# A change to a kernel

A Trainium2 kernel in raw Bass. Each change is traced through the code before it is run; then its result is given, and at the end why.

## The inputs

From the reference program:

~~~python
D_MODEL = 1024
BATCH = 1
SEQ = 1024
DEPTH = 2
DEC_BATCH = 8
DEC_SEQ = 16
PAST_LEN = 512
CHUNK = 64
N_MIXERS = 2
N_A = (DEPTH + 1) // 2
N_B = DEPTH // 2
A_HEADS = 16
A_KV_HEADS = 4
A_HEAD_DIM = D_MODEL // A_HEADS
A_GROUP = A_HEADS // A_KV_HEADS
IDX_HEADS = 8
IDX_DIM = 64
TOPK_MAX = 256
Q_BLOCK = 128
A_SPLITS = [A_HEADS * A_HEAD_DIM, A_KV_HEADS * A_HEAD_DIM, A_KV_HEADS * A_HEAD_DIM,
            IDX_HEADS * IDX_DIM, IDX_DIM, IDX_HEADS]
A_IN = sum(A_SPLITS)
GLA_HEADS = 4
GLA_DK = D_MODEL // 2 // GLA_HEADS
GLA_DV = D_MODEL // GLA_HEADS
GLA_RANK = 16
GLA_TAU = 16.0
GLA_CHUNK = 64
B_SPLITS = [GLA_HEADS * GLA_DK, GLA_HEADS * GLA_DK, GLA_HEADS * GLA_DV, D_MODEL, GLA_RANK]
B_IN = sum(B_SPLITS)
D_FF = 4 * D_MODEL
EPS = 1e-6
kernel_name = 'dsa_gla_streaming_encoder_step'
_drawn_inputs = setup_inputs
def setup_inputs(seed: int = 0) -> dict:
    key = jax.random.key(seed)
    ks = jax.random.split(key, 20)
    f32 = jnp.float32
    nrm = lambda k, shp, s: jax.random.normal(k, shp, f32) * s
    return {
        'x_prompt': nrm(ks[0], (BATCH, SEQ, D_MODEL), 1.0),
        'x_sample': nrm(ks[1], (DEC_BATCH, DEC_SEQ, D_MODEL), 1.0),
        'cache_k': nrm(ks[2], (N_A, DEC_BATCH, PAST_LEN, A_KV_HEADS, A_HEAD_DIM), 1.0),
        'cache_v': nrm(ks[3], (N_A, DEC_BATCH, PAST_LEN, A_KV_HEADS, A_HEAD_DIM), 1.0),
        'cache_kidx': nrm(ks[4], (N_A, DEC_BATCH, PAST_LEN, IDX_DIM), 1.0),
        'state_gla': nrm(ks[5], (N_B, DEC_BATCH, GLA_HEADS, GLA_DK, GLA_DV), 1.0),
        'norm_mix': 1.0 + nrm(ks[6], (DEPTH, D_MODEL), 0.01),
        'norm_ffn': 1.0 + nrm(ks[7], (DEPTH, D_MODEL), 0.01),
        'norm_final': 1.0 + nrm(ks[8], (D_MODEL,), 0.01),
        'a_w_in': nrm(ks[9], (N_A, D_MODEL, A_IN), D_MODEL ** -0.5),
        'a_w_o': nrm(ks[10], (N_A, A_HEADS * A_HEAD_DIM, D_MODEL), (A_HEADS * A_HEAD_DIM) ** -0.5),
        'b_w_in': nrm(ks[11], (N_B, D_MODEL, B_IN), D_MODEL ** -0.5),
        'b_w_a2': nrm(ks[12], (N_B, GLA_RANK, GLA_HEADS * GLA_DK), GLA_RANK ** -0.5),
        'b_b_a': nrm(ks[13], (N_B, GLA_HEADS * GLA_DK), 0.1),
        'b_norm': 1.0 + nrm(ks[14], (N_B, GLA_DV), 0.01),
        'b_w_o': nrm(ks[15], (N_B, GLA_HEADS * GLA_DV, D_MODEL), (GLA_HEADS * GLA_DV) ** -0.5),
        'ffn_w_up': nrm(ks[16], (DEPTH, D_MODEL, D_FF), D_MODEL ** -0.5),
        'ffn_w_down': nrm(ks[17], (DEPTH, D_FF, D_MODEL), D_FF ** -0.5),
    }
def setup_inputs(seed=0):
    import zlib
    import numpy as np
    out = dict(_drawn_inputs(seed))
    spreads = {}
    factors = {}
    for name, (base, spread) in spreads.items():
        noise = np.random.default_rng([zlib.crc32(name.encode()), seed]).standard_normal(out[name].shape)
        drawn = base * np.exp(spread * noise) if base else spread * noise
        out[name] = __import__('jax').numpy.asarray(drawn.astype(out[name].dtype))
    for name, factor in factors.items():
        out[name] = (out[name] * factor).astype(out[name].dtype)
    return out
~~~

## The kernel

This version passes the check below. Parts that the changes do not touch are left out, as marked.

~~~python
from contextlib import ExitStack
import numpy as np
import concourse.bass as bass
from concourse import mybir
F32 = mybir.dt.float32
F32R = mybir.dt.float32r
U32 = mybir.dt.uint32
BF16 = mybir.dt.bfloat16
F16 = mybir.dt.float16
ACT = mybir.ActivationFunctionType
ALU = mybir.AluOpType
AX = mybir.AxisListType
P = 128
D = 1024
KB = D // P
SEQ, DEC_B, DEC_T, PAST = 1024, 8, 16, 512
NT_P = SEQ // P
NT = NT_P + 1
TOK = NT * P
# ... lines 20 to 22 left out
HEADS, KVH, HD = 16, 4, 64
# ... lines 24 to 27 left out
GH, DK, DV, RANK = 4, 128, 256, 16
# ... lines 29 to 31 left out
CW = 256
# ... lines 33 to 40 left out
class Block:
# ... lines 42 to 51 left out
    def sb(self, name, shape, dt=F32):
        return self.ctx.enter_context(self.nc.sbuf_tensor(f"{self.name}_{name}", shape, dt))
    def ps(self, name, shape, dt=F32):
        return self.ctx.enter_context(self.nc.psum_tensor(f"{self.name}_{name}", shape, dt))
    def sem(self, name):
        self.sems.append(self.nc.alloc_semaphore(f"{self.name}_{name}"))
        return self.sems[-1]
class Shared:
    def __init__(self, nc, ctx, name, ident, weights=True):
        def sb(what, shape, dt=F32):
            return ctx.enter_context(nc.sbuf_tensor(f"{name}_{what}", shape, dt))
        self.ident, self.sb = ident, sb
# ... lines 64 to 67 left out
        sb = self.sb
        self.raw = sb("w_raw", [P, 2, KB, CW])
        self.whi, self.wlo = sb("w_hi", [P, 2, KB, CW], F32R), sb("w_lo", [P, 2, KB, CW], F32R)
class TokenStage:
# ... lines 72 to 81 left out
            self.psT = banks if banks is not None else b.ps(tag + "psT", [P, 2, 512])
# ... lines 83 to 124 left out
        for half in range(2):
# ... lines 126 to 154 left out
        for half in range(2):
# ... lines 156 to 160 left out
    def pe_transpose(self, e, t):
# ... lines 162 to 165 left out
        src = self.u[:, t % 2, :] if self.normed else self.tile(t)
        for half in range(2):
# ... lines 168 to 183 left out
class Gemm:
# ... lines 185 to 251 left out
    def sp_load_w(self, sp, ci):
        if ci > len(self.chunks) or (ci == len(self.chunks) and self.next_w is None):
            return
        src = self.next_w if ci == len(self.chunks) else self.chunks[ci]["w"]
# ... lines 256 to 276 left out
    def sp_load_res(self, sp, u):
        if self.residual is not None:
            if u["i"] >= self.NB:
                sp.wait_ge(self.unit_out, u["i"] - self.NB + 1)
            c0 = u["c"] * CW
# ... lines 282 to 286 left out
        for dst, view in u["stores"]:
# ... lines 288 to 340 left out
    def dve_evacuate(self, dve, u):
        self.wait_unit(dve, u)
        i, m, n, s = u["i"], u["m"], u["n"], u["i"] % self.NB
        src = self.acc[0:m, i % self.NA, 0:n]
# ... lines 345 to 364 left out
            st = TokenStage(b, sh, src_dram=src_dram, gamma=gamma, banks=b.ps("psT", [P, 4, 512]))
# ... lines 366 to 490 left out
def mlp_phase(nc, name, sh, h, w_up, w_down, next_gamma, next_w=None, y=None):
# ... lines 492 to 495 left out
    with Block(nc, name) as b:
# ... lines 497 to 519 left out
        with nc.Block() as block:
# ... lines 521 to 582 left out
            def _(pe):
                w_up_s, w_dn_s = (up_hi, up_lo), (dn_hi, dn_lo)
                x_s, hid_s = (sh.xhi, sh.xlo), (hid_hi, hid_lo)
                def body(i, first, last):
# ... lines 587 to 601 left out
                    for v in range(DU):
                        t, half = v // 2, v % 2
# ... lines 604 to 622 left out
            def _(dve):
                def body(i, first, last):
# ... lines 625 to 634 left out
                    for v in range(DU):
                        t, half = v // 2, v % 2
# ... lines 637 to 660 left out
class Choice:
# ... lines 662 to 668 left out
    def dve_round(self, dve, t):
# ... lines 670 to 677 left out
        if self.done[t] == ROUNDS:
            dve.wait_ge(self.replaced, self.rounds)
            dve.tensor_scalar(sc, sc, CUT, NEG, ALU.is_gt, ALU.mult).then_inc(self.bias_done, 1)
# ... lines 681 to 727 left out
class Found:
# ... lines 729 to 740 left out
    def dve_part(self, dve, i, part):
        t = SEARCHED[i]
        L = (t + 1) * P
# ... lines 744 to 765 left out
        else:
            self.step(dve.scalar_tensor_tensor(sc, sc, at, rank, ALU.is_lt, ALU.max))
            self.wait(dve)
            dve.tensor_scalar(sc, sc, NEG, None, ALU.mult).then_inc(self.bias_done, 1)
def project_and_score_phase(nc, name, sh, chunks, slot0, qiT, wt, ki_out, score, cache_ki, ki_new, same_frame, s_bias, found):
    L_S, PB, CR = PAST + DEC_T, PAST // P, 3
    PAD = (-TOPK_S) % 8
    S_ROUNDS = (TOPK_S + PAD) // 8
    with Block(nc, name) as b:
# ... lines 775 to 889 left out
        with nc.Block() as block:
            @block.sync
            def _(sp):
# ... lines 893 to 904 left out
                sp.dma_start(w_raw[:, :, :], wt[0:SEQ, :].rearrange("(t p) c -> p t c", p=P)).then_inc(w_loaded, 16)
# ... lines 906 to 916 left out
                for hh in range(IH):
                    sp.dma_start(qi_s[:, :, hh, :],
                                 qiT[hh * ID:(hh + 1) * ID, SEQ:TOK].rearrange("d (b t) -> d b t", t=DEC_T)).then_inc(qi_in, 16)
# ... lines 920 to 923 left out
                sp.dma_start(ident_of[:, :], same_frame[0][:, 0, 0:DEC_T]).then_inc(ws_in, 16)
# ... lines 925 to 957 left out
            def _(pe):
# ... lines 959 to 972 left out
                for kind, t, ih in plan:
                    if kind == "unit":
                        gm.pe_unit(pe, t)
                    elif kind == "index":
                        if ih == 0:
                            pe.wait_ge(q_lo_done, NUMBER[t] + 1)
                        dst = take_slot((kind, t, ih))
                        L = (t + 1) * P
# ... lines 981 to 987 left out
                    elif kind == "s_new":
                        pe.wait_ge(nki_in, 16)
                        dst = take_slot((kind, t, ih))
                        pe.transpose(dst[0:ID, 0, 0:P], nki[:, :], sh.ident[:, :]).then_inc(dots_done, 1)
                    elif kind == "s_turn":
                        pe.wait_ge(cki_in[t % CR], 16 * (t // CR + 1))
                        dst = take_slot((kind, t, ih))
# ... lines 995 to 997 left out
                    elif kind == "s_dots":
# ... lines 999 to 1001 left out
                        dst = take_slot((kind, t, ih))
# ... lines 1003 to 1016 left out
            def _(act):
                def q_hi(x):
# ... lines 1019 to 1021 left out
                    act.activation(q_split[:, x % 2, :, :], q_in[:, x % 2, :, :], ACT.Copy).then_inc(q_hi_done, 1)
                for u in gm.units[:FIRST]:
                    gm.act_evacuate(act, u)
                for r in range(2):
                    act.wait_ge(turned, r + 1)
                    act.activation(ki_hi[:, r * 512:(r + 1) * 512], slot[:, r, 0, :], ACT.Copy).then_inc(ki_hi_done, 1)
# ... lines 1028 to 1039 left out
                for kind, t, ih in plan:
# ... lines 1041 to 1051 left out
                    src = slot[:, n % 2, :, :]
                    if kind == "index":
                        L = (t + 1) * P
                        dst = take_ring((kind, t, ih))
                        act.activation(pieces(dst[:, 0:L], L), pieces(src, L), ACT.Relu, scale=ID ** -0.5).then_inc(relu_done, 1)
                        if ih == IH - 1 and NUMBER[t] + 2 < len(CHOICE):
                            q_hi(NUMBER[t] + 2)
                    elif kind == "s_new":
                        act.activation(nkiT[:, :], src[0:ID, 0, 0:P], ACT.Copy).then_inc(relu_done, 1)
                    elif kind == "s_turn":
                        if t >= 2:
                            act.wait_ge(dots_done, slot_no["s_dots", t - 2, 0] + 1)
                        act.activation(ckiT[:, t % 2, :], src[0:ID, 0, :], ACT.Copy).then_inc(relu_done, 1)
                    elif kind == "s_dots":
                        dst = take_ring((kind, t, ih))
# ... lines 1067 to 1069 left out
            def _(dve):
                se.dve_begin(dve)
                dve.wait_ge(w_loaded, 16)
                dve.tensor_scalar(w[:, :, :], w_raw[:, :, :], IH ** -0.5, None, ALU.mult).then_inc(w_done, 1)
# ... lines 1074 to 1080 left out
                for kind, t, x in plan:
                    if kind == "s_new":
                        dve.wait_ge(ws_in, 16 * (IH + 1))
                        dve.tensor_scalar(ws[:, :], ws_raw[:, :], IH ** -0.5, None, ALU.mult).then_inc(ws_done, 1)
                        dve.wait_ge(ws_done, 1)
                        dve.wait_ge(sel_zero, 1)
                        dve.tensor_tensor(sel[:, :].rearrange("p (s n) -> p s n", s=DEC_B)[:, :, 0:DEC_T],
                                          ident_of[:, :].unsqueeze(1).broadcast_to([P, DEC_B, DEC_T]),
                                          ws[:, :].unsqueeze(2).broadcast_to([P, DEC_B, DEC_T]), ALU.mult).then_inc(sel_done, 1)
# ... lines 1090 to 1093 left out
                    elif kind == "s_round":
# ... lines 1095 to 1102 left out
                        if t == S_ROUNDS - 1:
                            dve.wait_ge(s_replaced, S_ROUNDS)
                            dve.tensor_scalar(s_bias[:, :], s_score[:, 0:L_S], CUT, NEG, ALU.is_gt, ALU.mult).then_inc(s_bias_done, 1)
                    elif kind == "index":
                        rn = ring_no[kind, t, x]
                        sc, L = ch.scores(t), (t + 1) * P
                        dve.wait_ge(relu_done, slot_no[kind, t, x] + 1)
                        if x == 0:
                            dve.tensor_scalar(sc, rl[:, rn % RR, 0:L], w[:, t, 0:1], None, ALU.mult).then_inc(scored, 1)
                        else:
                            dve.wait_ge(scored, n)
                            dve.scalar_tensor_tensor(sc, rl[:, rn % RR, 0:L], w[:, t, x:x + 1], sc, ALU.mult, ALU.add)\
                                .then_inc(scored, 1)
                        n += 1
                        if x == IH - 1:
                            dve.wait_ge(scored, n)
                            dve.memset(sc[0:CHUNK, L - CHUNK:L], FILL).then_inc(filled, 1)
                    elif kind == "probe":
                        se.dve_step(dve, t)
                    elif kind == "round":
# ... lines 1123 to 1126 left out
def attention_phase(nc, name, ident, qT, k_out, v_out, score, cache_k, cache_v, k_new, v_new, s_bias, rows_table, o, found, begun):
    SAMPLE = NT_P
    ORDER = [SAMPLE, 7, 6, 5, 4, 1, 3, 0, 2]
    PROMPT = [t for t in ORDER if t != SAMPLE]
    GH4 = HEADS // KVH
    PAIRS, PB, L_S = KVH // 2, PAST // P, PAST + DEC_T
    assert DEC_B * PAIRS == HEADS
    SR = 3
    N = NT * HEADS
    tile_at = lambda n: ORDER[n // HEADS]
    start_of = {t: HEADS * i for i, t in enumerate(ORDER)}
# ... lines 1138 to 1143 stand in the diff
        if n + 1 < N and tile_at(n + 1) == SAMPLE:
            key_bank[n + 1] = banks
            banks += 1
        if n in PREP:
            prep_bank[PREP[n]] = banks
            banks += 1
        if n >= 2:
            nb = -(-length(n - 2) // (4 * P))
# ... lines 1152 to 1157 stand in the diff
    STORES = lambda t: PAIRS * 2 * GH4 if t == SAMPLE else 1
    def stored_before(i):
        return 16 * sum(STORES(ORDER[j]) for j in range(i % 2, i, 2))
    left = [t for t in CHOICE if t not in SEARCHED for _ in range(ROUNDS - begun.get(t, 0))]
    late = [t for t in CHOICE if t in left]
    PARTS = {}
    for i, t in enumerate(SEARCHED):
        for part in range(Found.PARTS):
            PARTS[(1, 2, 4, 7, 10)[part] if i == 0 else HEADS + 2 * part] = (i, part)
    rounds_at = []
    for n in range(N):
        now = [left.pop(0)] if left and n >= 3 and n not in PARTS else []
        assert not left or n < start_of[left[0]] - 1
        rounds_at.append(now)
    assert not left
    with Block(nc, name) as b:
        ch, fo = Choice(b, score, begun), Found(b, score, found)
        kin = b.sb("k_in", [P, NT_P, KVH, HD])
        twice = b.sb("k_twice", [P, 2, KVH, 2, HD])
        vin = b.sb("v_in", [P, NT_P, KVH * HD])
# ... lines 1178 to 1184 stand in the diff
        rows_raw, rows_of = b.sb("rows_raw", [P, DEC_B, P]), b.sb("rows_of", [P, DEC_B, P], BF16)
# ... lines 1186 to 1198 stand in the diff
        ck_in, cv_in = ([b.sem(f"{what}_in{i}") for i in range(SR)] for what in ("ck", "cv"))
        q_hi_done, q_lo_done = b.sem("q_hi_done"), b.sem("q_lo_done")
        qs_done, k_doubled, k_lo_done, new_v_in = b.sem("qs_done"), b.sem("k_doubled"), b.sem("k_lo_done"), b.sem("new_v_in")
# ... lines 1202 to 1207 stand in the diff
            @block.sync
            def _(sp):
                def load_q(x):
                    t = PROMPT[x]
                    if x >= 2:
                        sp.wait_ge(q_hi_done, x - 1)
                        sp.wait_ge(q_lo_done, x - 1)
                    for r in range(2):
                        sp.dma_start(q_in[r * HD:(r + 1) * HD, x % 2, :, :],
                                     qT[:, t * P:(t + 1) * P].rearrange("(h d) n -> d h n", d=HD))\
                            .then_inc(q_loaded[x % 2], 16)
                def load_stream(s):
                    last = start_of[SAMPLE] + (s - SR + 1) * PAIRS - 1
                    if s >= SR:
                        sp.wait_ge(turned, key_bank[last] + 1)
                    sp.dma_start(ck[:, s % SR, :, :], cache_k[s].rearrange("(k p) c -> p k c", p=P)).then_inc(ck_in[s % SR], 16)
                    if s >= SR:
                        sp.wait_ge(pv_done, last + 1)
                    sp.dma_start(cv[:, s % SR, :, :], cache_v[s].rearrange("(k p) c -> p k c", p=P)).then_inc(cv_in[s % SR], 16)
                sp.dma_start(rows_raw[:, :, :], rows_table).then_inc(rows_in, 16)
                sp.dma_start(nk[:, :], k_new).then_inc(new_in, 16)
                for v in range(KVH):
                    sp.dma_start(q_new[(v % 2) * HD:(v % 2 + 1) * HD, v // 2, :, :],
                                 qT[v * GH4 * HD:(v + 1) * GH4 * HD, SEQ:TOK].rearrange("(g d) n -> d g n", d=HD))\
                        .then_inc(qs_in, 16)
                load_stream(0)
                sp.dma_start(nv[:, :, :], v_new.rearrange("(b t) c -> t b c", t=DEC_T)).then_inc(new_v_in, 16)
# ... lines 1235 to 1243 left out
                sp.dma_start(vin[:, :, :], v_out.rearrange("(t p) c -> p t c", p=P)).then_inc(v_loaded, 16)
                load_stream(6)
                load_stream(7)
                for i, t in enumerate(ORDER):
                    if t != SAMPLE and prompt_no[t] + 2 < NT_P:
                        load_q(prompt_no[t] + 2)
                    sp.wait_ge(o_done, outs(KVH * (i + 1)))
                    if t != SAMPLE:
                        sp.dma_start(o[t * P:(t + 1) * P, :], ot[:, i % 2, :]).then_inc(o_stored[i % 2], 16)
                        continue
                    rows = o[SEQ:TOK, :].rearrange("(s t) (a c) -> a t s c", t=DEC_T, a=PAIRS)
                    for r in range(2):
                        for g in range(GH4):
                            p0, c0 = r * HD + g * DEC_T, (r * GH4 + g) * HD
                            tile = ot[p0:p0 + DEC_T, i % 2, :].rearrange("p (s a d) -> p s a d", a=PAIRS, d=HD)
                            for a in range(PAIRS):
                                sp.dma_start(rows[a][:, :, c0:c0 + HD], tile[:, :, a, :]).then_inc(o_stored[i % 2], 16)
# ... lines 1261 to 1263 left out
            def _(pool):
# ... lines 1265 to 1278 left out
                for x in range(NT_P):
                    pool.wait_ge(q_hi_done, x + 1)
                    pool.tensor_tensor(q_split[HD:P, x % 2, :, :], q_in[HD:P, x % 2, :, :],
                                       q_split[HD:P, x % 2, :, :].bitcast(F32), ALU.subtract).then_inc(q_lo_done, 1)
            @block.tensor
            def _(pe):
                def bank_free(i):
                    if i >= 2:
                        pe.wait_ge(turned_out, i - 1)
# ... lines 1288 to 1290 left out
                for pair in range(PAIRS):
                    mm = pe.transpose(psT[:, 0, pair * P:(pair + 1) * P], nk[:, pair * P:(pair + 1) * P], ident[:, :])
                mm.then_inc(turned, 1)
                def turn_prompt_keys(r):
# ... lines 1295 to 1297 left out
                    for v in range(KVH):
                        mm = pe.transpose(psT[:, i % 2, v * P:(v + 1) * P], twice[:, r % 2, v, :, :].rearrange("p r d -> p (r d)"), ident[:, :])
                    mm.then_inc(turned, 1)
                def turn_keys(n):
                    (s, pair), i = stream(n), key_bank[n]
                    bank_free(i)
                    pe.wait_ge(ck_in[s % SR], 16 * (s // SR + 1))
                    for k in range(PB):
                        mm = pe.transpose(psT[:, i % 2, k * P:(k + 1) * P], ck[:, s % SR, k, pair * P:(pair + 1) * P],
                                          ident[:, :])
                    mm.then_inc(turned, 1)
                def logits(n):
                    t, L, hd = tile_at(n), length(n), n % HEADS
                    if n >= 2:
                        pe.wait_ge(masked, n - 1)
                    if t == SAMPLE:
                        s, pair = stream(n)
                        pe.wait_ge(turned_out, key_bank[n] + 1)
                        if n == 0:
                            pe.wait_ge(qs_done, 2 * PAIRS)
                            pe.wait_ge(rows_done, 1)
                        H = L // 2
                        for j in range(2):
                            pe.matmul(slot[:, n % 2, j, 0:H], rows_of[:, s, :], s_bias[:, j * H:(j + 1) * H], start=True, stop=False)
                        for j, c0, rhs in ((0, 0, ckT[:, n % 2, 0:H]), (1, 0, ckT[:, n % 2, H:PAST]),
                                           (1, PAST - H, nkT[:, pair, s * DEC_T:(s + 1) * DEC_T])):
# ... lines 1324 to 1331 stand in the diff
                        for j in range(k):
                            cols = slice(j * L // k, (j + 1) * L // k)
                            for y, keys in enumerate((k_hi, k_lo)):
                                mm = pe.matmul(slot[:, n % 2, j, 0:L // k], q_split[:, x % 2, hd, :],
                                               keys[:, hd // GH4, cols], start=(y == 0), stop=(y == 1))
                    mm.then_inc(qk_done, 1)
                def turn(n):
                    pe.wait_ge(exp_done, n + 1)
                    for x, i in enumerate(bank_of[n]):
                        bank_free(i)
                        for j, c0 in enumerate(range(4 * x * P, min(4 * (x + 1) * P, length(n)), P)):
# ... lines 1343 to 1372 stand in the diff
                        turn_prompt_keys(PREP[n])
                    if 0 <= n < N:
# ... lines 1375 to 1382 stand in the diff
                    act.wait_ge(q_loaded[x % 2], 32 * (x // 2 + 1))
                    if x >= 2:
                        act.wait_ge(qk_done, start_of[PROMPT[x - 2]] + HEADS)
                    act.activation(q_split[:, x % 2, :, :], q_in[:, x % 2, :, :], ACT.Copy).then_inc(q_hi_done, 1)
                act.wait_ge(rows_in, 16)
                act.activation(rows_of[:, :, :], rows_raw[:, :, :], ACT.Copy).then_inc(rows_done, 1)
                act.wait_ge(turned, 1)
                act.activation(nkT[:, :, :], psT[:, 0, 0:PAIRS * P].rearrange("p (a n) -> p a n", n=P), ACT.Copy)\
                    .then_inc(turned_out, 1)
                act.wait_ge(qs_in, 16 * KVH)
                act.wait_ge(qs_zero, 1)
                for r in range(2):
                    for pair in range(PAIRS):
                        half = slice(r * HD, (r + 1) * HD)
                        act.activation(q_s[half, pair, :, half].rearrange("p b (g t) -> p g b t", t=DEC_T),
                                       q_new[half, pair, :, :].rearrange("p g (b t) -> p g b t", t=DEC_T), ACT.Copy)\
                            .then_inc(qs_done, 1)
                def prompt_keys_hi(r):
                    i = prep_bank[r]
                    act.wait_ge(turned, i + 1)
                    act.activation(k_hi[:, :, r * P:(r + 1) * P], psT[:, i % 2, :].rearrange("p (v n) -> p v n", v=KVH),
                                   ACT.Copy).then_inc(turned_out, 1)
                def keys_out(n):
                    i = key_bank[n]
                    act.wait_ge(turned, i + 1)
                    if n >= 2:
                        act.wait_ge(qk_done, n - 1)
                    act.activation(ckT[:, n % 2, :], psT[:, i % 2, :], ACT.Copy).then_inc(turned_out, 1)
# ... lines 1411 to 1424 stand in the diff
                        prompt_keys_hi(PREP[n])
                    if n == 9:
# ... lines 1427 to 1434 stand in the diff
                        if n >= 4 * GH4:
                            act.wait_ge(rden_done, n // GH4 - 3)
                        x = lg[:, n % LR, 0:L]
                        act.activation(x, x, ACT.Exp, bias=nm[:, n % 4:n % 4 + 1], scale=-1.0,
                                       accum_out=den[:, n // GH4 % 4, n % GH4:n % GH4 + 1]).then_inc(exp_done, 1)
                        if n % HEADS == HEADS - 1 and t != SAMPLE and prompt_no[t] + 2 < NT_P:
                            q_hi(prompt_no[t] + 2)
            @block.vector
            def _(dve):
                def prompt_keys_lo(r):
                    i, cols = prep_bank[r], slice(r * P, (r + 1) * P)
                    dve.wait_ge(turned_out, i + 1)
                    dve.tensor_tensor(k_lo[:, :, cols], psT[:, i % 2, :].rearrange("p (v n) -> p v n", v=KVH),
                                      k_hi[:, :, cols].bitcast(F32), ALU.subtract).then_inc(k_lo_done, 1)
                def finish(g):
                    i, x = g // KVH, g % KVH
# ... lines 1451 to 1469 stand in the diff
                            prompt_keys_lo(PREP[n])
                        dve.wait_ge(qk_done, n + 1)
                        if n == start_of[t] and (t < T0 or t == SAMPLE):
                            dve.wait_ge(opened, 2 + T0)
                        if n == start_of[t] and t in SEARCHED:
                            dve.wait_ge(fo.bias_done, SEARCHED.index(t) + 1)
                        if n == start_of[t] and t in late:
                            dve.wait_ge(ch.bias_done, late.index(t) + 1)
                        if n >= LR:
                            dve.wait_ge(turned, bank_of[n - LR][-1] + 1)
                            dve.wait_ge(exp_done, n - LR + 1)
                        bias = open_[:, t, 0:L] if t < T0 else ch.scores(t) if t != SAMPLE else None
                        bias = none[:, :].unsqueeze(1).broadcast_to([P, 2, L // 2]) if t == SAMPLE else pieces(bias, L)
                        dve.tensor_tensor_reduce(pieces(lg[:, n % LR, 0:L], L), pieces(slot[:, n % 2, :, :], L),
                                                 bias, -1.0, -FILL, ALU.add, ALU.min,
                                                 nm[:, n % 4:n % 4 + 1]).then_inc(masked, 1)
                        if n in PARTS:
# ... lines 1487 to 1494 stand in the diff
        for x in range(P // DEC_T):
            for f in range(DEC_T):
                m[0, x * DEC_T + f, s, s * DEC_T + f] = 1.0
                m[1, s * DEC_T + f, s, x * DEC_T + f] = 1.0
    return m
def project_and_level_phase(nc, name, sh, chunks, slot0, qT, kT, aT, w_a2, b_a, masks, starts, ends, A_d, qe_d, kdT_d):
# ... lines 1501 to 1503 left out
    with Block(nc, name) as b:
# ... lines 1505 to 1511 left out
        X, A = b.sb("X", [P, XR, HW]), b.sb("A", [P, 2, HW])
        e_b, d_end, e_end = b.sb("e_b", [P, HW]), b.sb("d_end", [P, HW]), b.sb("e_end", [P, HW])
        qe, kd, kdT = b.sb("qe", [P, 2, HW]), b.sb("kd", [P, HW]), b.sb("kdT", [P, 2, HW])
        G = b.ps("G", [P, 2, 512])
        zp, tp = b.ps("z", [P, 512]), b.ps("tp", [P, 512])
# ... lines 1517 to 1568 left out
        with nc.Block() as block:
            @block.sync
            def _(sp):
# ... lines 1572 to 1588 left out
                sp.dma_start(start[:, :, :], starts.rearrange("(a r) n -> a r n", a=1).broadcast_to([P, 2, HW])).then_inc(const_in, 16)
                sp.dma_start(mask[:, :, :], masks.rearrange("l s t -> s l t")).then_inc(const_in, 16)
                load(1)
                for kind, x, *_ in plan:
# ... lines 1593 to 1596 left out
                    elif kind == "store":
                        i, rows = x % 2, slice(x * P, (x + 1) * P)
                        sp.wait_ge(g_out, last_g[x] + 1)
                        sp.dma_start(A_d[rows, :], A[:, i, :]).then_inc(A_stored[i], 16)
                        sp.wait_ge(qe_done, x + 1)
                        sp.dma_start(qe_d[rows, :], qe[:, i, :]).then_inc(qe_stored[i], 16)
                        sp.wait_ge(kdT_done, x + 1)
                        sp.dma_start(kdT_d[rows, :], kdT[:, i, :]).then_inc(kdT_stored[i], 16)
# ... lines 1605 to 1611 left out
            def _(pool):
# ... lines 1613 to 1615 left out
                for kind, x, *_ in plan:
                    if kind == "operands":
# ... lines 1618 to 1627 left out
                        pool.tensor_tensor(xs[:, :, 0, :], ks[:, :, 0, :], ds[:, :, 0, :], ALU.mult).then_inc(x_done, 1)
                        pool.tensor_tensor(xs[:, :, 1, :], qs[:, :, 1, :], ds[:, :, 1, :], ALU.mult).then_inc(x_done, 1)
# ... lines 1630 to 1684 left out
            def _(act):
                gm.act_w_hi(act, 1)
                for kind, t, *_ in plan:
# ... lines 1688 to 1723 left out
                    elif kind == "turned":
# ... lines 1725 to 1727 left out
                        act.activation(kdT[:, t % 2, :], tp[:, :], ACT.Copy).then_inc(kdT_done, 1)
            @block.vector
            def _(dve):
                dve.wait_ge(const_in, 16 * 2)
                for kind, t, *more in plan:
# ... lines 1733 to 1754 left out
                    elif kind == "product":
# ... lines 1756 to 1758 left out
                        g, dst = (z.rearrange("p (h n) -> p h n", h=GH) for z in (G[:, m % 2, :], A[:, t % 2, :]))
                        if i == NL:
                            if t >= 2:
                                dve.wait_ge(A_stored[t % 2], 16 * (t // 2))
                            dve.tensor_tensor(dst, g, mk, ALU.mult).then_inc(g_out, 1)
                        else:
                            dve.wait_ge(g_out, m)
                            dve.copy_predicated(dst, mk.bitcast(U32), g).then_inc(g_out, 1)
# ... lines 1767 to 1777 left out
def state_phase(nc, name, sh, A_d, qe_d, kdT_d, v, g, ends, b_norm, state, stream_of, prompt_state, sample_state):
    HW = GH * P
    R = 3
# ... lines 1781 to 1790 left out
    with Block(nc, name) as b:
        rows, bn, mhalf = b.sb("rows", [P, DEC_B]), b.sb("bn", [P, DV]), b.sb("mhalf", [P, GH])
# ... lines 1793 to 1804 left out
        dS_done, S_done, o_done = b.sem("dS_done"), b.sem("S_done"), b.sem("o_done")
# ... lines 1806 to 1810 left out
        with nc.Block() as block:
            @block.sync
            def _(sp):
                def load(i):
                    t, x = ST_ORDER[i], i % R
                    rw = slice(t * P, (t + 1) * P)
                    if i >= R:
                        sp.wait_ge(o_done, i - R + 1)
                    if t < NT_P:
                        sp.dma_start(kdT[:, x, :], kdT_d[rw, :]).then_inc(att_in[x], 16)
                    for dst, src in ((A, A_d), (qe, qe_d)):
                        sp.dma_start(dst[:, x, :], src[rw, :]).then_inc(att_in[x], 16)
# ... lines 1823 to 1829 left out
                sp.dma_start(rows[:, :], stream_of).then_inc(const_in, 16)
# ... lines 1831 to 1834 left out
                sp.dma_start(kdT_s[:, :], kdT_d[SEQ:TOK, :]).then_inc(sample_in, 16)
                sp.dma_start(v_s[:, :], v[SEQ:TOK, :]).then_inc(sample_in, 16)
                for i in range(R, NT):
                    load(i)
                for t in range(NT_P):
# ... lines 1840 to 1842 left out
                    for s in ST_STREAMS.get(t, ()):
                        sp.wait_ge(S_done, GH * (gain_no["stream", s] + 1))
# ... lines 1845 to 1847 left out
            def _(pool):
                pool.memset(mhalf[:, :], -0.5).then_inc(mhalf_done, 1)
                pool.wait_ge(mhalf_done, 1)
                def gates(i):
                    x = gate[:, i % 2, :]
                    pool.wait_ge(sig_done, i + 1)
                    pool.tensor_tensor(x, x, gt[:, i % R, :], ALU.mult).then_inc(silu_done, 1)
# ... lines 1855 to 1862 left out
                for i in range(NT):
# ... lines 1864 to 1866 left out
                    pool.tensor_scalar(ms[:, i % 2, :], ss[:, i % 2, :], 1.0 / DV, EPS, ALU.mult, ALU.add).then_inc(ms_done, 1)
# ... lines 1868 to 1871 left out
                    if i == 1:
# ... lines 1873 to 1875 left out
                        for s in range(DEC_B):
                            cols = slice(s * DEC_T, (s + 1) * DEC_T)
                            src = qe[:, at % R, :].rearrange("p (h n) -> p h n", h=GH)
                            pool.tensor_copy(qe_s[:, s, :, cols], src[:, :, cols]).then_inc(qs_done, 1)
            @block.tensor
            def _(pe):
# ... lines 1882 to 1890 left out
                for i, t in enumerate(ST_ORDER):
# ... lines 1892 to 1915 left out
                    mm.then_inc(o_done, 1)
# ... lines 1917 to 1923 left out
            def _(act):
# ... lines 1925 to 1930 left out
                for i in range(NT):
                    if i + 1 < NT:
                        sigmoid(i + 1)
                    act.wait_ge(o_done, i + 1)
# ... lines 1935 to 1946 left out
            def _(dve):
                def states(t):
                    n = gain_no["prompt", t]
                    if t >= 2:
                        dve.wait_ge(o_done, ST_PLACE[t - 1] + 1)
                    for hd in range(GH):
# ... lines 1953 to 1956 left out
                        else:
                            if hd == 0:
                                dve.wait_ge(S_done, GH * (gain_no["prompt", t - 1] + 1))
                            dve.scalar_tensor_tensor(S[:, t % 2, hd, :], S[:, (t - 1) % 2, hd, :],
                                                     ends[:, GH * t + hd:GH * t + hd + 1], dS[:, hd, :],
                                                     ALU.mult, ALU.add).then_inc(S_done, 1)
# ... lines 1963 to 2012 left out
def encoder(nc, x_prompt, x_sample, cache_k, cache_v, cache_kidx, state_gla, norm_mix, norm_ffn, norm_final,
# ... lines 2014 to 2026 left out
        return nc.dram_tensor(name, (rows, cols), F32, kind="Internal").ap()
    qT, qiT, wt, o = dram("qT", D, TOK), dram("qiT", IH * ID, TOK), dram("wt", TOK, IH), dram("o", TOK, D)
    gq, gk, ga = dram("gq", GH * DK, TOK), dram("gk", GH * DK, TOK), dram("ga", RANK, TOK)
    gv, gg, hd = dram("gv", TOK, D), dram("gg", TOK, D), dram("hd", TOK, D)
# ... lines 2031 to 2033 left out
    def to_T(dst, r0, cols=CW):
        return lambda u: [(dst[r0 + u["j"]:r0 + u["j"] + u["m"], u["g"] * GW:(u["g"] + 1) * GW],
                           lambda s, m=u["m"]: s[0:m, :])]
    def to_N(tile, c0=0, n=CW, s0=0):
# ... lines 2038 to 2042 left out
    with ExitStack() as ctx:
        ident = ctx.enter_context(nc.sbuf_tensor("ident", [P, P], F32))
# ... lines 2045 to 2075 left out
        rest = [chunk(w1, 2 * HK + c, CW, "N", "copy", to_N(tile_of(gv), c)) for c in range(0, D, CW)]
        rest += [chunk(w1, 2 * HK + D + c, CW, "N", "copy", to_N(tile_of(gg), c)) for c in range(0, D, CW)]
# ... lines 2078 to 2117 left out
~~~

## The check

Each version is built for the chip and then run in the instruction-level simulator with its race detector on. The run must end, and the outputs must be finite and agree with the reference within bounds. A version can fail by a data race, a semaphore race, a deadlock, NaN or inf, wrong values, a read of memory that it has not written, or a refusal by the build. The simulator fills memory that was never written with NaN and refuses most reads of bytes that still belong to an earlier tile.

## Change 1, to the kernel above

~~~diff
--- before.py
+++ after.py
@@ -1138,6 +1138,16 @@
     prompt_no = {t: i for i, t in enumerate(PROMPT)}
     length = lambda n: L_S if tile_at(n) == SAMPLE else (tile_at(n) + 1) * P
     stream = lambda n: ((n - start_of[SAMPLE]) // PAIRS, n % PAIRS)
+    assert start_of[SAMPLE] == 0
+    NQ = (N - HEADS) // GH4
+    quad_at = lambda q: HEADS + GH4 * q
+    VALUES_AT = {quad_at(q) + 6 + 2 * half: (q, half) for q in range(NQ) for half in range(2)}
+    OUT_AT, BACK_AT, FINISH_AT = ({quad_at(q) + later: q for q in range(NQ)} for later in (9, 10, 11))
+    def quad(q):
+        return q % (HEADS // GH4) // 2, q % 2
+    def head(n):
+        pair, y = quad((n - HEADS) // GH4)
+        return (2 * pair + n % GH4 // 2) * GH4 + 2 * y + n % 2
     PREP = {n: r for r, n in enumerate((3, 5, 6, 8, 9, 11, 12, 14))}
     key_bank, prep_bank, bank_of, banks = {}, {}, {}, 1
     for n in range(-1, N + 2):
@@ -1152,6 +1162,7 @@
             bank_of[n - 2] = list(range(banks, banks + nb))
             banks += nb
     prep_at = {i: r for r, i in prep_bank.items()}
+    probs_slot = lambda n: 2 * SR + n % 2 if n < HEADS else n % (2 * SR + 2)
     def outs(g):
         first = start_of[SAMPLE] // GH4
         return g + max(0, min(g - first, HEADS // GH4))
@@ -1178,7 +1189,10 @@
         k_hi, k_lo = b.sb("k_hi", [P, KVH, SEQ], F32R), b.sb("k_lo", [P, KVH, SEQ], F32R)
         q_in, q_split = b.sb("q_in", [P, 2, HEADS, P]), b.sb("q_split", [P, 2, HEADS, P], F32R)
         q_s, q_new = b.sb("q_streams", [P, PAIRS, DEC_B, P]), b.sb("q_new", [P, PAIRS, GH4, P])
-        ck, cv = b.sb("cached_k", [P, SR, PB, KVH * HD]), b.sb("cached_v", [P, SR, PB, KVH * HD])
+        PR = 2 * SR + 2
+        probs_T = b.sb("probs_T", [P, PR, SEQ])
+        ck, cv = (probs_T[:, i * SR:(i + 1) * SR, :].rearrange("p s (k c) -> p s k c", k=PB) for i in range(2))
+        oT = b.sb("oT", [P, 2, 2 * P])
         nk, nkT = b.sb("new_k", [P, KVH * HD]), b.sb("new_kT", [P, PAIRS, P])
         nv, ckT = b.sb("new_v", [DEC_T, DEC_B, KVH * HD]), b.sb("cached_kT", [P, 2, PAST])
         open_, none = b.sb("open", [P, T0, T0 * P]), b.sb("none", [P, L_S // 2])
@@ -1186,13 +1200,12 @@
         rows_in, rows_done = b.sem("rows_in"), b.sem("rows_done")
         LR = 4
         lg = b.sb("logits", [P, LR, SEQ])
-        probs_T = b.sb("probs_T", [P, 2, SEQ])
         nm = b.sb("neg_max", [P, 4])
         den, rden = b.sb("den", [P, 4, GH4]), b.sb("rden", [P, 2, GH4])
         ot = b.sb("o_tile", [P, 2, D])
         slot = b.ps("slot", [P, 2, 2, 512])
         psT = b.ps("psT", [P, 2, 512])
-        pv = b.ps("pv", [P, 2, GH4, P])
+        pv = b.ps("pv", [P, 2, 512])
         k_loaded, v_loaded, new_in = b.sem("k_loaded"), b.sem("v_loaded"), b.sem("new_in")
         q_loaded = [b.sem("q_loaded0"), b.sem("q_loaded1")]
         qs_zero, qs_in = b.sem("qs_zero"), b.sem("qs_in")
@@ -1202,6 +1215,7 @@
         opened = b.sem("opened")
         qk_done, masked, exp_done = b.sem("qk_done"), b.sem("masked"), b.sem("exp_done")
         turned, turned_out, pv_done = b.sem("turned"), b.sem("turned_out"), b.sem("pv_done")
+        values_done, oT_out, turned_back = b.sem("values_done"), b.sem("oT_out"), b.sem("turned_back")
         rden_done, o_done = b.sem("rden_done"), b.sem("o_done")
         o_stored = [b.sem("o_stored0"), b.sem("o_stored1")]
         with nc.Block() as block:
@@ -1324,8 +1338,8 @@
                             mm = pe.matmul(slot[:, n % 2, j, c0:c0 + rhs.shape[1]], q_s[:, pair, s, :], rhs,
                                            start=False, stop=(j == 0 or c0 > 0))
                     else:
-                        x, k = prompt_no[t], 1 if L <= 512 else 2
-                        if hd == 0:
+                        x, k, hd = prompt_no[t], 1 if L <= 512 else 2, head(n)
+                        if n == start_of[t]:
                             pe.wait_ge(q_lo_done, x + 1)
                         if n == start_of[PROMPT[0]]:
                             pe.wait_ge(k_lo_done, NT_P)
@@ -1343,30 +1357,41 @@
                             w = min(P, length(n) - c0)
                             mm = pe.transpose(psT[0:w, i % 2, j * P:(j + 1) * P], lg[:, n % LR, c0:c0 + w], ident[:, :])
                         mm.then_inc(turned, 1)
-                def values(n):
-                    t, dst = tile_at(n), pv[:, n // GH4 % 2, n % GH4, :]
+                def stream_values(n):
+                    dst = pv[:, n // GH4 % 2, n % GH4 * P:(n % GH4 + 1) * P]
                     pe.wait_ge(turned_out, bank_of[n][-1] + 1)
                     if n >= 2 * GH4 and n % GH4 == 0:
                         pe.wait_ge(o_done, outs(n // GH4 - 1))
-                    if t == SAMPLE:
-                        s, pair = stream(n)
-                        pe.wait_ge(cv_in[s % SR], 16 * (s // SR + 1))
-                        if n == 0:
-                            pe.wait_ge(new_v_in, 16)
-                        for k in range(PB):
-                            pe.matmul(dst, probs_T[:, n % 2, k * P:(k + 1) * P],
-                                      cv[:, s % SR, k, pair * P:(pair + 1) * P], start=(k == 0), stop=False)
-                        mm = pe.matmul(dst, probs_T[0:DEC_T, n % 2, PAST:PAST + P], nv[:, s, pair * P:(pair + 1) * P],
-                                       start=False, stop=True)
-                    else:
-                        pair = n % HEADS // (2 * GH4)
-                        if n == start_of[PROMPT[0]]:
+                    s, pair = stream(n)
+                    pe.wait_ge(cv_in[s % SR], 16 * (s // SR + 1))
+                    if n == 0:
+                        pe.wait_ge(new_v_in, 16)
+                    for k in range(PB):
+                        pe.matmul(dst, probs_T[:, probs_slot(n), k * P:(k + 1) * P],
+                                  cv[:, s % SR, k, pair * P:(pair + 1) * P], start=(k == 0), stop=False)
+                    pe.matmul(dst, probs_T[0:DEC_T, probs_slot(n), PAST:PAST + P], nv[:, s, pair * P:(pair + 1) * P],
+                              start=False, stop=True).then_inc(pv_done, 1)
+                def values(q, half):
+                    n0, (pair, _) = quad_at(q), quad(q)
+                    J = tile_at(n0) + 1
+                    if half == 0:
+                        pe.wait_ge(turned_out, bank_of[n0 + GH4 - 1][-1] + 1)
+                        pe.wait_ge(o_done, outs(HEADS // GH4 + q - 1))
+                        if q == 0:
                             pe.wait_ge(v_loaded, 16)
-                        for j in range(t + 1):
-                            mm = pe.matmul(dst, probs_T[:, n % 2, j * P:(j + 1) * P],
-                                           vin[:, j, pair * P:(pair + 1) * P], start=(j == 0), stop=(j == t))
-                    mm.then_inc(pv_done, 1)
-                for n in range(-1, N + 3):
+                    for j in range(J * half // 2, J * (half + 1) // 2):
+                        for r in range(2):
+                            v, s0 = 2 * pair + r, probs_slot(n0 + 2 * r)
+                            mm = pe.matmul(pv[r * HD:(r + 1) * HD, q % 2, 0:2 * P], vin[:, j, v * HD:(v + 1) * HD],
+                                           probs_T[:, s0:s0 + 2, j * P:(j + 1) * P], start=(j == 0), stop=(j == J - 1))
+                    if half == 1:
+                        mm.then_inc(values_done, 1)
+                def turn_back(q):
+                    pe.wait_ge(oT_out, q + 1)
+                    for x in range(2):
+                        mm = pe.transpose(pv[:, q % 2, (2 + x) * P:(3 + x) * P], oT[:, q % 2, x * P:(x + 1) * P], ident[:, :])
+                    mm.then_inc(turned_back, 1)
+                for n in range(-1, N + 8):
                     if n + 1 in key_bank:
                         turn_keys(n + 1)
                     if n in PREP:
@@ -1375,8 +1400,12 @@
                         logits(n)
                     if 2 <= n < N + 2:
                         turn(n - 2)
-                    if n >= 3:
-                        values(n - 3)
+                    if 3 <= n < HEADS + 3:
+                        stream_values(n - 3)
+                    if n in VALUES_AT:
+                        values(*VALUES_AT[n])
+                    if n in BACK_AT:
+                        turn_back(BACK_AT[n])
             @block.scalar
             def _(act):
                 def q_hi(x):
@@ -1411,14 +1440,24 @@
                 def turn_out(n):
                     for x, i in enumerate(bank_of[n]):
                         act.wait_ge(turned, i + 1)
-                        if n >= 2:
-                            act.wait_ge(pv_done, n - 1)
+                        if n < HEADS:
+                            if n >= 2:
+                                act.wait_ge(pv_done, n - 1)
+                        elif n < HEADS + 2 * GH4:
+                            act.wait_ge(pv_done, HEADS)
+                        else:
+                            act.wait_ge(values_done, (n - HEADS) // GH4 - 1)
                         c0, c1 = 4 * x * P, min(4 * (x + 1) * P, length(n))
                         rows = P if (c1 - c0) % P == 0 else c1 - c0
                         cols = max(c1 - c0, P)
-                        act.activation(probs_T[0:rows, n % 2, c0:c0 + cols], psT[0:rows, i % 2, 0:cols], ACT.Copy)\
+                        act.activation(probs_T[0:rows, probs_slot(n), c0:c0 + cols], psT[0:rows, i % 2, 0:cols], ACT.Copy)\
                             .then_inc(turned_out, 1)
-                for n in range(-1, N + 2):
+                def oT_copy(q):
+                    act.wait_ge(values_done, q + 1)
+                    if q >= 2:
+                        act.wait_ge(turned_back, q - 1)
+                    act.activation(oT[:, q % 2, :], pv[:, q % 2, 0:2 * P], ACT.Copy).then_inc(oT_out, 1)
+                for n in range(-1, N + 6):
                     if n + 1 in key_bank:
                         keys_out(n + 1)
                     if n in PREP:
@@ -1427,8 +1466,10 @@
                         q_hi(0)
                     if n == 11:
                         q_hi(1)
-                    if n >= 2:
+                    if 2 <= n < N + 2:
                         turn_out(n - 2)
+                    if n in OUT_AT:
+                        oT_copy(OUT_AT[n])
                     if 0 <= n < N:
                         t, L = tile_at(n), length(n)
                         act.wait_ge(masked, n + 1)
@@ -1451,19 +1492,25 @@
                     dve.wait_ge(exp_done, GH4 * (g + 1))
                     dve.reciprocal(rden[:, g % 2, :], den[:, g % 4, :]).then_inc(rden_done, 1)
                     dve.wait_ge(rden_done, g + 1)
-                    dve.wait_ge(pv_done, GH4 * (g + 1))
                     if x == 0 and stored_before(i):
                         dve.wait_ge(o_stored[i % 2], stored_before(i))
-                    dst = ot[:, i % 2, x * GH4 * HD:(x + 1) * GH4 * HD].rearrange("p (h d) -> p h d", d=HD)
-                    by = rden[:, g % 2, :].unsqueeze(2).broadcast_to([P, GH4, HD])
                     if ORDER[i] == SAMPLE:
+                        dve.wait_ge(pv_done, GH4 * (g + 1))
+                        dst = ot[:, i % 2, x * GH4 * HD:(x + 1) * GH4 * HD].rearrange("p (h d) -> p h d", d=HD)
+                        by = rden[:, g % 2, :].unsqueeze(2).broadcast_to([P, GH4, HD])
                         for r in range(2):
                             half = slice(r * HD, (r + 1) * HD)
-                            dve.tensor_tensor(dst[half], pv[half, g % 2, :, half], by[half], ALU.mult).then_inc(o_done, 1)
+                            src = pv[half, g % 2, :].rearrange("p (h c) -> p h c", h=GH4)
+                            dve.tensor_tensor(dst[half], src[:, :, half], by[half], ALU.mult).then_inc(o_done, 1)
                     else:
-                        dve.tensor_tensor(dst, pv[:, g % 2, :, (x % 2) * HD:(x % 2 + 1) * HD], by, ALU.mult)\
+                        q = g - HEADS // GH4
+                        dve.wait_ge(turned_back, q + 1)
+                        pair, y = quad(q)
+                        dst = ot[:, i % 2, :].rearrange("p (a r y x d) -> p a r y x d", a=PAIRS, r=2, y=2, x=2)[:, pair, :, y, :, :]
+                        by = rden[:, g % 2, :].rearrange("p (r x) -> p r x", r=2).unsqueeze(3).broadcast_to([P, 2, 2, HD])
+                        dve.tensor_tensor(dst, pv[:, q % 2, 2 * P:4 * P].rearrange("p (x r d) -> p r x d", x=2, r=2), by, ALU.mult)\
                             .then_inc(o_done, 1)
-                for n in range(N + 4):
+                for n in range(N + 8):
                     if n < N:
                         t, L = tile_at(n), length(n)
                         if n in PREP:
@@ -1487,8 +1534,10 @@
                             fo.dve_part(dve, *PARTS[n])
                         for tt in rounds_at[n]:
                             ch.dve_round(dve, tt)
-                    if n >= GH4 and n % GH4 == GH4 - 1:
+                    if GH4 <= n < HEADS + GH4 and n % GH4 == GH4 - 1:
                         finish(n // GH4 - 1)
+                    if n in FINISH_AT:
+                        finish(HEADS // GH4 + FINISH_AT[n])
 def same_frame_table():
     m = np.zeros((2, P, DEC_B, P), np.float32)
     for s in range(DEC_B):
~~~

### Trace

**Step 1. The diff, hunk by hunk.**
- Index helpers: `NQ`, `quad_at`, `VALUES_AT`, `OUT_AT`, `BACK_AT`, `FINISH_AT`, `quad`, `head`.
- `probs_slot`: 6 + n%2 for stream units, n%8 afterwards.
- SBUF: `probs_T` grows to 8 slots, `ck` and `cv` become views of slots 0-2 and 3-5, and `oT` is added.
- PSUM: `pv` becomes [P, 2, 512].
- Semaphores: `values_done`, `oT_out`, `turned_back`.
- PE: `logits` uses `head(n)`; `values` splits into `stream_values` and the swapped `values(q, half)`; `turn_back` is new; loop to N+8.
- ACT: `turn_out` waits change, `oT_copy` is new, loop to N+6.
- DVE: `finish` reads turned-back columns; loop to N+8.

**Step 2. Constants and space.** N = 144, HEADS = 16, GH4 = 4, so NQ = 32 and `quad_at(31)` = 140. Old `probs_T` plus `ck` and `cv` took 8192 + 24576 bytes per partition; the new ring takes 8·4096 = 32768, the same. `oT` adds 2048 bytes. The full total includes left-out tiles and cannot be formed. A slot holds 1024 floats = PB·256, so the views fit. PSUM is 4 + 2 + 2 = 8 banks, and `pv` keeps its size.

**Step 3. Head order.** For n = 16..19, `quad(0)` = (0, 0) gives heads 0, 1, 4, 5. n = 20..23 gives 2, 3, 6, 7; n = 24..27 gives 8, 9, 12, 13; n = 28..31 gives 10, 11, 14, 15. Every head occurs once. The key index `hd // GH4` = 2·pair + r follows the new head. The `q_lo_done` wait moves to `n == start_of[t]`; it is still the tile's first unit.

**Step 4. Do aliased cache slots get overwritten early?** Stream probabilities use slots 6 and 7, outside both views. The first write to slot 0 is `turn_out(16)`, under `act.wait_ge(pv_done, HEADS)`. Sixteen increments mean `stream_values(15)` finished, hence all `cv` reads. The `ck` transposes precede it on PE, and the Trainium skill's page "TensorE: Matmul & The Clock Gate" says matmuls complete in program order. Streams 6 and 7 were loaded before PE could read them. `load_stream` waits reach at most pv_done 12 (s = 7: last = 11), so ending at 16 starves nothing there. Slots 6 and 7 at n = 22, 23 are covered by the same 16.

**Step 5. Ring reuse among prompt units.** n = 24 writes slot 0 again and waits `values_done` ≥ 1, which is quad 0, the reader of slots 0-3. n = 28 waits for 2 and writes slots 4-7. n = 140 waits for 30, quad 29, whose units 132..135 held slots 4-7; 140%8 = 4. Matches. Readers: `values(q, 0)` waits for the last bank of n0+3, and ACT evacuates in order, so all four slots are filled for columns 0 to L. Slices `s0:s0+2` start at an even slot, so none crosses 8.

**Step 6. The swapped matmul.** `vin` [128 keys, 64] is stationary and `probs_T` [128, 2, 128] is moving: output [64, 256], fp32, within one bank. Output starts at partitions 0 or 64. The two r groups are open at once in one bank, each with its own `start`. Could one clear the other's bits? The skill's page "PSUM — Partial Sum Buffer" says clearing is per bank and quadrant and groups in different quadrants are independent. Quadrants 0-1 and 2-3 are disjoint. Both use all 128 rows, so these are column tiles and no row-tile clash arises. For t = 0, J = 1: half 0 runs `range(0, 0)` and half 1 runs j = 0 with start and stop both true, so `mm` exists. For J = 8 the halves are 0..3 and 4..7.

**Step 7. Does anything start in that bank between the halves?** Half 0 is at n0+6, half 1 at n0+8. `turn_back(q-1)` falls at n0+6 in bank (q-1)%2, the other one. Stream writes ended at PE trip 18, before quad 0's trip 22. Nothing does.

**Step 8. `pv` bank ownership.** Quad 0 waits `outs(3)` = 6: stream group 2, last in bank 0, is finished. Quad 1 waits `outs(4)` = 8, group 3. Quad 2 waits `outs(5)` = 9, quad 0's finish. In a quad the chain is values_done → `oT_copy` (ACT read) → oT_out → `turn_back` (PE write of columns 256..511) → turned_back → DVE read → o_done. PE, ACT and DVE thus never touch one bank together; neighbouring quads use the other bank. `oT` is reused after `turned_back` ≥ q-1, the transpose of q-2.

**Step 9. Output layout.** The transpose of `oT[:, x]` puts tokens on partitions and (r d) in columns (2+x)·128. The source view `(x r d) -> p r x d` matches destination `(a r y x d)`: head 8a + 4r + 2y + x, equal to `head(n)`. The denominator column n%4 = 2r + x matches `(r x)`. Each operand has three free dims and one input is PSUM, which fits the 3-D patterns of `tensor_tensor`. All four quads precede the store wait `outs(KVH * (i + 1))`: i = 1 asks for 12 = 8 + 4. The sample branch's reshaped `pv` has the old column layout.

**Step 10. Can the lags deadlock?** For n0 = 16: PE trip 22 `values(0,0)` needs `turn_out(19)`, ACT trip 21. PE 24 does half 1. ACT 25 copies after `turn_out(23)`, which needs PE 25. PE 26 runs `values(1,0)`, then `turn_back(0)`, needing ACT 25. DVE 27 finishes. PE 30 needs that o_done, and DVE 27 needs only PE 27 for its logits. At the change-over PE 18 runs `turn(16)` into two banks; its second needs the last bank of unit 15, evacuated at ACT 17 with pv_done 14. `turn_out(16)` then waits for pv_done 16 at the end of PE 18, while `turn(17)` is at PE 19. No cycle.

**Step 11. Denominator ring and tail.** Sample finishes occur at 7, 11, 15, 19, then 27 onwards, in group order. The last copy is at ACT 149 (bound 150), turn-back at PE 150 (bound 152), finish at DVE 151 (bound 152). `turn_out` is now capped at N+2. `rounds_at[n]` stays under n < N.

**Step 12. Weighing.** No fault stands. The riskiest new access is the write of `probs_T` slot 0 over `ck`, closed by `act.wait_ge(pv_done, HEADS)`. Residual doubts are the unprinted SBUF total with 2048 bytes more, and the builder's view of a 2-D output beside a 3-D moving operand, on which the Trainium skill does not say. The forecast is a pass.

Verdict before the run: it passes the check (chance of passing: 86 in 100).

### Result

The version passed the check. It also gave the right result on a Trainium2 chip.

## Why change 1 passed

A near version deadlocked:

~~~text
DeadlockException: Deadlock detected!
simulate(): machine quiescent with 17 timeline(s) still parked — deadlock:
  core 0 I-3747: parked on SemWait { wait: SyncWait { sync_type: semaphore, id: 133, ant_name: Some("att_pv_done"), wait_mode: sem_ge_imm, wait_value: Some(2), wait_reg: None }, receive_overhead_ns: 0 }
  core 0 I-3841: parked on SemWait { wait: SyncWait { sync_type: semaphore, id: 131, ant_name: Some("att_turned"), wait_mode: sem_ge_imm, wait_value: Some(9), wait_reg: None }, receive_overhead_ns: 35 }
[cut]
~~~

From that version to this one:

~~~diff
--- before.py
+++ after.py
@@ -1377,6 +1377,5 @@
                     if half == 0:
                         pe.wait_ge(turned_out, bank_of[n0 + GH4 - 1][-1] + 1)
-                        if q < 2:
-                            pe.wait_ge(o_done, outs(HEADS // GH4 + q - 1))
+                        pe.wait_ge(o_done, outs(HEADS // GH4 + q - 1))
                         if q == 0:
                             pe.wait_ge(v_loaded, 16)
@@ -1390,6 +1389,4 @@
                 def turn_back(q):
                     pe.wait_ge(oT_out, q + 1)
-                    if q >= 2:
-                        pe.wait_ge(o_done, outs(HEADS // GH4 + q - 1))
                     for x in range(2):
                         mm = pe.transpose(pv[:, q % 2, (2 + x) * P:(3 + x) * P], oT[:, q % 2, x * P:(x + 1) * P], ident[:, :])
@@ -1444,6 +1441,7 @@
                     for x, i in enumerate(bank_of[n]):
                         act.wait_ge(turned, i + 1)
-                        if 2 <= n < HEADS:
-                            act.wait_ge(pv_done, n - 1)
+                        if n < HEADS:
+                            if n >= 2:
+                                act.wait_ge(pv_done, n - 1)
                         elif n < HEADS + 2 * GH4:
                             act.wait_ge(pv_done, HEADS)
~~~

The easiest place to break is `turn_out` at n = 0 and 1. The passing kernel nests the test: under `if n < HEADS:` the wait `act.wait_ge(pv_done, n - 1)` stands only for `n >= 2`, so the first two units wait for no product.

The near version wrote `if 2 <= n < HEADS:`, so n = 0 fell into `elif n < HEADS + 2 * GH4:` and waited for `pv_done` ≥ 16. PE comes to `turn_keys(4)` in trip 3. Its bank is 7, and `bank_free` asks `turned_out` ≥ 6, which is the first evacuation of `turn_out(0)`. `stream_values(0)`, the first to raise `pv_done`, stands behind that wait in PE's order, so neither moves.

The message fits. `att_pv_done` ≥ 2 is likely `load_stream(3)`, where last = 1. `att_turned` stands at 7, after banks 0 to 6, so a wait for 9 (bank 8, the first `PREP` bank) stays parked; its owner is likely in left-out lines. ACT's own wait for 16 is not in the printed part of the message.

The rule comes from the code: a wait must be reachable by increments that do not lie behind it. The other two differing hunks move an `o_done` wait; this deadlock does not need them, and their effect alone was not run.

The trace in hindsight. The forecast was right. Steps 4, 5, 8 and 10 carried it: ring reuse, `pv` bank ownership and the lags of the prompt quads.

Step 4 is false where it says "reach at most pv_done 12 (s = 7: last = 11)": (7 - 3 + 1)·2 - 1 gives last = 9 and a wait for 10, so its conclusion stands.

Step 10 tested the change-over and the quads but never the first two stream units, where the near version hung; no step did.

The result settles both doubts of step 12: the space fits, and the builder takes the 2-D output beside the 3-D moving operand. The space total itself rests on left-out tiles.

To carry over. When a wait in a software-pipelined loop is split into `if` / `elif` by unit number, evaluate the chain for units 0 and 1, which used to wait for nothing, and check that no later branch catches them with a count raised only behind them.
